# A change to a kernel

A Trainium2 kernel in raw Bass. Each change is traced through the code before it is run; then its result is given, and at the end why.

## The inputs

From the reference program:

~~~python
D_MODEL = 1024
BATCH = 1
SEQ = 256
DEPTH = 1
CHUNK = 64
Q_BLOCK = 128
EPS = 1e-6
FOX_HEADS = 4
FOX_DIM = 128
GDN_HEADS = 4
GDN_DK = 128
GDN_DV = 128
GDN_CONV = 4
SB_HEADS = 4
SB_DIM = 128
MEM_TOKENS = 256
MEM_HEADS = 4
MEM_DIM = 128
D_FF = 2816
FFN_CONV = 3
N_BRANCH = 3
FOX_W = FOX_HEADS * FOX_DIM
GDN_KW = GDN_HEADS * GDN_DK
GDN_VW = GDN_HEADS * GDN_DV
SB_W = SB_HEADS * SB_DIM
MEM_W = MEM_HEADS * MEM_DIM
IN_SPLITS = (
    FOX_W, FOX_W, FOX_W, FOX_HEADS,
    GDN_KW, GDN_KW, GDN_VW, GDN_HEADS, GDN_HEADS, GDN_VW,
    SB_W, SB_W, SB_W,
    N_BRANCH * D_MODEL,
)
N_IN = sum(IN_SPLITS)
D_MIX = D_MODEL
N_ATTN_HEADS = 8
ATTN_HEAD_DIM = 64
D_ATTN = N_ATTN_HEADS * ATTN_HEAD_DIM
D_POOL = D_MIX - D_ATTN
POOL_WINDOWS = (2, 4, 8, 16)
N_POOL_GROUPS = len(POOL_WINDOWS)
POOL_GROUP_DIM = D_POOL // N_POOL_GROUPS
D_IN = 3 * D_ATTN + D_POOL
MOBA_BLOCK = 256
MOBA_TOPK = 3
Q_CHUNK = 32
N_MEM = 256
XA_HEADS = 4
XA_HEAD_DIM = D_MODEL // XA_HEADS
def setup_inputs(seed=0):
    out = dict(first_inputs(seed))
    for name, value in second_inputs(seed + 1).items():
        if name != "x":
            out[name + "_2"] = value
    return out
def setup_inputs(seed=0):
    import zlib
    import numpy as np
    out = dict(_drawn_inputs(seed))
    spreads = {}
    factors = {'norm_mix': 3.277,
     'fox_qnorm': 8.0,
     'fox_knorm': 8.0,
     'gdn_onorm': 6.936,
     'gate_bias': 8.0,
     'norm_xq': 8.0,
     'norm_mem': 8.0,
     'mq_norm': 8.0,
     'mk_norm': 8.0,
     'norm_ffn': 12.602,
     'ffn_conv_b': 24.774,
     'ffn1_pre_g_2': 64.0,
     'ffn1_post_g_2': 64.0,
     'mix_pre_g_2': 48.081,
     'pool_scale_2': 56.432,
     'mix_post_g_2': 54.945,
     'xa_pre_g_2': 8.0,
     'mem_g_2': 6.633,
     'xa_post_g_2': 63.22,
     'ffn2_pre_g_2': 64.0,
     'ffn2_post_g_2': 64.0}
    for name, (base, spread) in spreads.items():
        noise = np.random.default_rng([zlib.crc32(name.encode()), seed]).standard_normal(out[name].shape)
        drawn = base * np.exp(spread * noise) if base else spread * noise
        out[name] = __import__('jax').numpy.asarray(drawn.astype(out[name].dtype))
    for name, factor in factors.items():
        out[name] = (out[name] * factor).astype(out[name].dtype)
    return out
~~~

## The kernel

This version passes the check below. Parts that the changes do not touch are left out, as marked.

~~~python
from contextlib import ExitStack
import numpy as np
import concourse.bass as bass
from concourse import mybir
F32 = mybir.dt.float32
F32R = mybir.dt.float32r
ALU = mybir.AluOpType
ACT = mybir.ActivationFunctionType
AX_X = mybir.AxisListType.X
P = 128
T = 256
NT = T // P
D = 1024
KD = D // P
HD = 128
NH = 4
DFF = 2816
KF = DFF // P
EPS = 1e-6
# ... lines 20 to 28 stand in the diff
    return PAIRS if name in ("norm_mem", "mem_g_2") else TURNS
FQ, FK, FV, FF = 0, 512, 1024, 1536
GQ = 1540
# ... lines 32 to 37 left out
def param_columns():
    col, n = {}, 0
    for name, rows in [("norm_mix", 8), ("norm_xq", 8), ("norm_mem", 8), ("norm_ffn", 8), ("ffn1_pre_g_2", 8),
                       ("mix_pre_g_2", 8), ("xa_pre_g_2", 8), ("mem_g_2", 8), ("ffn2_pre_g_2", 8),
# ... lines 42 to 51 left out
ROUGH = {"lo": 2.29, "hi": 1.92, "add": 1.23, "copy": 1.2, "cv_mul": 0.9, "cv_add": 2.2, "cv_silu": 0.63, "gated": 1.35,
         "ns": 1.06, "nr": 0.42, "nd": 0.66, "nh": 0.95, "nl": 0.48, "resid": 1.22, "gsig": 4.6, "gzs": 4.0, "tables": 1.5,
         "hn_sum": 0.86, "hn_sq": 0.63, "hn_r": 1.3, "hn_mul": 0.75,
         "rows0": 0.41, "rows0p": 1.3, "rows1": 1.3, "rows2": 2.4, "rows3": 5.3, "rows4": 0.9, "rows5": 0.42, "rows6": 0.5,
         "rows7": 0.7, "heads_apart": 2.2,
         "g_dec": 0.86, "g_mask": 1.3, "g_exp": 1.25, "g_kk": 1.8, "g_m": 2.4, "g_eye": 1.3, "g_turn": 1.8, "g_kb": 2.0,
         "g_vb": 1.0, "l_mask": 1.7, "l_u": 0.9, "l_uc": 0.63, "l_x": 1.8, "l_upd": 1.3, "g_uw": 1.8, "g_u": 0.6, "g_w": 0.63,
         "g_bc": 0.9, "g_egc": 0.63, "g_qg": 0.6, "r_ws": 0.9, "r_vn": 0.6, "r_o": 1.8, "r_oc": 0.35, "r_s": 1.1,
# ... lines 60 to 65 stand in the diff
        self.count = {"pe": 0, "act": 0, "dve": 0, "pool": 0}
        self.clock, self.ended = {"pe": 0.0, "act": 0.0, "dve": 0.0, "pool": 0.0}, {}
        self.norm_base, self.chunks, self.bank_read, self.bank_wait, self.ready, self.fresh = {}, [], {}, {}, {}, {}
        self.quartered = set()
    def add(self, engine, name, *args, behind=0.0):
        if name == "lo":
            behind = self.ended["hi", args[0]]
        elif name == "hi" and ("mm", args[0] - RING, 1) in self.ended:
            behind = self.ended["mm", args[0] - RING, 1]
        elif engine == "pe" and name in ("mm", "mma"):
# ... lines 76 to 81 stand in the diff
            if name == "mma" or ("mma", *args) in self.ended:
                cost /= 2
        self.clock[engine] = max(self.clock[engine], behind) + cost
        self.ended[(name, *args)] = self.clock[engine] + 0.12
        self.count[engine] += 1
        self.steps.append((engine, name, args))
        self.number[(name, *args)] = self.count[engine]
        self.engine[name] = engine
    def take(self, user, banks, reader):
        self.bank_wait[user] = [r for r in dict.fromkeys(self.bank_read.get(b) for b in banks) if r]
        for b in banks:
            self.bank_read[b] = reader
def build_chunks(w):
# ... lines 95 to 97 left out
    def cols(name, c0, x, banks, evac, **k):
        out.append(dict(kind="A", srcs=[((0, 256), kpn(w[name][:, c0:c0 + 256]))], x=x, banks=banks, evac=evac, **k))
# ... lines 100 to 103 left out
    def wide(name, c0, x, evac, banks=None, **k):
        out.append(dict(kind="W", srcs=[((0, 256), kpn(w[name][:, c0:c0 + 256]))], x=x, banks=banks or two_banks(), evac=evac, **k))
    def vals(name, c0, x, evac, banks=None, halves=(0, 1), **k):
        banks = banks or two_banks()
        for half in halves:
            out.append(dict(kind="V", half=half, srcs=[((0, 512), kpn(w[name][512 * half:512 * half + 512, c0:c0 + 512]))],
                            x=x, banks=banks, evac=evac if half else None, **k))
    def rows(name, n, x, evac, base, order=None):
        for nth, j in enumerate(order or range(n)):
            out.append(dict(kind="R", j=j, first=nth == 0, last=nth == n - 1,
                            srcs=[((0, 1024), kpn(w[name][256 * j:256 * j + 256, :]))],
                            x=x, banks=tuple(range(base, base + 4)), evac=evac if nth == n - 1 else None, name=name))
# ... lines 116 to 118 left out
    out.append(dict(kind="S", srcs=[((0, 8), kpn(w[win][:, GB:GB + 8])), ((8, 12), kpn(w[win][:, FF:FF + 4])),
# ... lines 120 to 132 left out
    for br in BRANCHES:
        name = ("w_oa", "w_ob", "w_oc")[br]
        for i in range(2):
            out.append(dict(kind="O", srcs=[((0, 512), kpn(w[name][:, 512 * i:512 * i + 512]))], x="y%d" % br, br=br,
                            i=i, banks=(2 * i, 2 * i + 1), evac="gated"))
    rows("w_out", 4, "x", "resid", 4)
    for i in range(2):
        wide("w_mkv", 256 * i, "m1", "add", ((2, 3), (0, 1))[i], to="mk", i=i)
    for i in range(2):
        wide("w_mq", 256 * i, "x", "add", ((2, 3), (0, 1))[i], to="mq", i=i)
    vals("w_mkv", 512, "m1", "vcopy", (6, 7), to="mv")
    def xa_k(i, banks=None):
        wide("xa_wkv_2", 256 * i, "m2", "add", banks, to="xk", i=i)
    def xa_v(i, banks=None):
        vals("xa_wkv_2", 1024 + 512 * i, "m2", "vcopy", banks, to="xv%d" % i)
# ... lines 148 to 185 left out
def build_plan(chunks):
    pl = Plan()
    pl.chunks = chunks
    n = len(chunks)
    side, late = [], []
    ready = {f"y{br}": [("yl", br)] for br in range(3)}
    for j in range(2):
        ready["ym", j] = [("ol", "mem", 2 * j), ("ol", "mem", 2 * j + 1)]
# ... lines 194 to 199 stand in the diff
                 "z_s": ("sk", 1), "z_o": ("sv", None)}.get(name) or (None, None)
        for c, ch in enumerate(chunks):
            if to and ch.get("to") == to and ch.get("i") == i and ch["evac"]:
                return pl.ended.get(("copy" if i is None else "add", c), 1e9)
        return 0.0
    def fits(chain):
        link_ = chain[0]
        ready_ = finished.get(id(chain), 0.0)
# ... lines 208 to 210 left out
        return ready_ <= pl.clock["pe"] + EARLY
    def hook(force=False):
        chosen = [chain for chain in side if chain and (force or fits(chain))]
        links = [chain.pop(0) for chain in chosen]
        for i in range(max((len(link_) for link_ in links), default=0)):
            for chain, link_ in zip(chosen, links):
                if i < len(link_):
                    finished[id(chain)] = place(link_[i], finished.get(id(chain), 0.0))
        side[:] = [chain for chain in side if chain]
    def place(s, behind=0.0):
        if callable(s):
# ... lines 222 to 228 stand in the diff
    def split(c):
        if c < n:
            pl.add("act", "hi", c)
            pl.add("dve", "lo", c)
    def mm(c, early=True, mid=(), keep=False):
        ch = chunks[c]
        if ch["x"][0] == "h":
            pl.ready[c] = [("fl", int(ch["x"][1]), ch["j"])]
        elif ch["x"] in ("x", "m1", "m2"):
            pl.ready[c], pl.fresh[c] = [], ready[ch["x"]]
            if ch["kind"] != "V" or ch["half"]:
                ready[ch["x"]] = None
        elif ch["kind"] == "R":
# ... lines 242 to 247 stand in the diff
        end = {"conv": ("cv_add", c), "vcopy": ("copy", c), "add": ("add", c),
               "rows": ("rows0",), "gated": ("gated", c), "resid": ("resid", c), "post": ("post2", c)}
        if ch["kind"] in "AWOS":
# ... lines 251 to 255 left out
        elif ch["kind"] == "V" and ch["half"] == 0:
            pl.take(("mm", c, 0), ch["banks"], ("copy", c + 1))
        elif ch["kind"] == "R" and ch["first"]:
            e = c
            while not chunks[e]["last"]:
# ... lines 261 to 270 left out
        if ev == "resid":
            pl.add("dve", "resid", c, 0)
            pl.add("act", "ns", norm_after(c), 0)
        elif ev == "post":
# ... lines 275 to 277 left out
        hook()
# ... lines 279 to 282 left out
        elif ev == "conv":
            pl.add("act", "cv_mul", c)
            pl.add("dve", "cv_add", c)
            late.append(("act", "cv_silu", c))
        elif ev == "vcopy":
            pl.add("act", "copy", c)
        elif ev == "add" and not keep:
            pl.add("dve", "add", c)
        elif ev == "gate":
            pl.add("dve", "ga", ch["f"], ch["i"])
            late.append(("act", "fs", ch["f"], ch["i"]))
        elif ev == "gated":
            pl.add("dve", "gated", c)
        elif ev == "resid":
            pl.add("dve", "resid", c, 1)
            pl.add("act", "nr", norm_after(c), 0)
            pl.add("act", "ns", norm_after(c), 1)
            pl.add("dve", "nd", norm_after(c), 0)
            pl.add("act", "nr", norm_after(c), 1)
            pl.add("dve", "nd", norm_after(c), 1)
        elif ev == "post":
            post(c, 1)
        elif ev == "ffn":
# ... lines 306 to 315 left out
        hook()
    def quarter(c, part):
        if side:
            pl.add("pe", "mma", c, part)
            hook()
            pl.quartered.add((c, part))
    def norm_after(c):
        return {"w_out": "norm_xq", "w_mo": "norm_ffn", "w_down": "ffn1_pre_g_2", "ffn1_w_down_2": "mix_pre_g_2",
# ... lines 324 to 331 left out
    def norm_scale(name, *ts):
        for t in ts or range(NT):
            pl.add("act", "ns", name, t)
            pl.add("act", "nr", name, t)
            pl.add("dve", "nd", name, t)
    def fill_and_turn(c, name, base):
        pl.add("act", "hi", c + LEAD)
        mm(c, early=False, keep=True)
        norm_turn(name, base)
        pl.add("dve", "add", c)
        pl.add("dve", "lo", c + LEAD)
    def norm_turn(name, base, into="x"):
        pl.norm_base[name] = base
        for j, ks in enumerate(turns(name)):
            pl.take(("nt", name, j), (base + j % 4,), ("nl", name, ks[-1]))
            pl.add("pe", "nt", name, j)
            pl.add("act", "nh", name, j)
            for k in ks:
                pl.add("dve", "nl", name, k)
        ready[into] = ("nl", name)
    def hn(*jobs):
        links = [[("act", "hn_sq", jobs[0])]]
        for n, job in enumerate(jobs):
            links.append([("pe", "hn_sum", job), ("act", "hn_r", job), ("dve", "hn_mul", job)]
                         + [("act", "hn_sq", after) for after in jobs[n + 1:n + 2]])
        return links
    def gdn(t):
        c = [[("pe", "g_dec", t), ("dve", "g_mask", t), ("act", "g_exp", t)],
# ... lines 360 to 365 left out
        c += [[("pe", "g_uw", t), ("dve", "g_u", t), ("act", "g_w", t)],
              [("pe", "g_bc", t), ("act", "g_egc", t), ("dve", "g_qg", t)]]
        for j in range(2):
# ... lines 369 to 388 stand in the diff
        return [[("pe", "z_s", h), ("act", "z_e", h), ("dve", "z_lk", h)],
                [("pe", "z_rc", h), ("dve", "z_w", h), ("act", "z_x", h)],
                [("pe", "z_o", h), ("act", "z_oc", h)]]
# ... lines 392 to 396 left out
    norm_turn("norm_mix", 4)
    split(1)
    pl.add("pool", "consts2")
    c = 0
    for _ in range(7):
# ... lines 402 to 411 stand in the diff
    a += hn("go0", "go1")
    side.append(a)
# ... lines 414 to 416 left out
    b += hn("fq0", "fq1", "fk0", "fk1")
    side.append(b)
# ... lines 419 to 426 stand in the diff
        mm(c)
        c += 1
    for h in range(NH):
        b += stick(h)
    for br in BRANCHES[:2]:
        b += [[("act", "yh", br), ("dve", "yl", br)]]
    if not any(chain is b for chain in side):
        side.append(b)
# ... lines 435 to 442 left out
    def blend(*qs):
        for q in qs:
            pl.add("dve", "mix", q)
            pl.add("act", "mixh", q)
            pl.add("dve", "mixl", q)
    for nth, br in enumerate(BRANCHES):
        pl.add("act", "gsig", br)
        mm(c)
        if nth == 0:
            pl.add("act", "yh", BRANCHES[2])
            pl.add("dve", "yl", BRANCHES[2])
# ... lines 454 to 463 left out
    blend(2, 3)
    norm_scale("norm_mem")
# ... lines 466 to 472 stand in the diff
    mm(c)
    fill_and_turn(c + 1, "norm_xq", 4)
    c += 2
    side.append(hn("mk0", "mk1"))
    pl.add("pool", "mem2_load")
    mm(c)
    norm_scale("mem_g_2")
    mm(c + 1)
# ... lines 481 to 494 stand in the diff
    mm(c)
    drain()
# ... lines 497 to 513 left out
    norm_turn("mix_pre_g_2", 4)
# ... lines 515 to 518 left out
    for g in range(4):
        pl.add("pool", "pl_win", g)
    mm(c + 2)
# ... lines 522 to 528 stand in the diff
    pl.take(("pl_mm",), (2, 3), ("pl_l",))
    mm(c, mid=[("pe", "pl_mm"), ("act", "pl_h"), ("dve", "pl_l")])
    c += 1
    for j in range(2):
        ready["y5", j] = [("ol", "moba", 4 * j + 2), ("ol", "moba", 4 * j + 3)]
        ready["y5", 2 + j] = [("pl_l",)]
# ... lines 535 to 543 left out
    c += 2
    norm_turn("xa_pre_g_2", 0)
    for i in range(4):
# ... lines 547 to 553 stand in the diff
        hook(True)
    mm(c)
    mm(c + 1)
# ... lines 557 to 561 left out
    norm_turn("ffn2_pre_g_2", 0)
# ... lines 563 to 567 left out
def two_blocks_kernel(nc, w, out):
# ... lines 569 to 571 left out
    with ExitStack() as fixed:
        def sb(name, shape, dt=F32, stack=fixed):
            return stack.enter_context(nc.sbuf_tensor(name, shape, dt))
# ... lines 575 to 578 left out
        xhl = sb("xhl", [P, KD, 2, T], F32R)
# ... lines 580 to 608 left out
        gq_ = sb("gq_", [P, NH, T], stack=r1)
# ... lines 610 to 618 left out
        gk_ = sb("gk_", [P, NH, T], stack=r1a)
        gv_ = sb("gv_", [P, NH, T], stack=r1a)
        gz_ = sb("gz_", [P, NH, T], stack=r1a)
        gM, gAT, gX, gY, gU, gMs0, gMs1, gKb, gVb, gKt, gS = (
# ... lines 623 to 688 left out
        pe_done, act_done, dve_done, pool_done = (sem(s) for s in ("pe_done", "act_done", "dve_done", "pool_done"))
# ... lines 690 to 694 left out
        def at(name, *args):
            return plan.number[(name, *args)]
        landed, used = [], [0] * RING
        for c, ch in enumerate(chunks):
            used[c % RING] += 16 * len(ch["srcs"])
            landed.append(used[c % RING])
        LOG_EXP = "natural_log_exp_and_others"
        last = {ch["name"]: c for c, ch in enumerate(chunks) if ch["kind"] == "R"}
        LAST_ROWS = {"norm_xq": last["w_out"], "norm_ffn": last["w_mo"], "ffn1_pre_g_2": last["w_down"],
                     "mix_pre_g_2": last["ffn1_w_down_2"], "xa_pre_g_2": last["w_out_2"], "ffn2_pre_g_2": last["xa_wo_2"]}
        NORM_BEFORE = {"norm_xq": "norm_mem", "mem_g_2": "norm_xq", "norm_ffn": "mem_g_2", "ffn1_pre_g_2": "norm_ffn"}
# ... lines 706 to 710 left out
        def chunk_of(to, i):
            return max(c for c, ch in enumerate(chunks)
                       if (ch.get("to") == to or ch["evac"] == to) and (i is None or ch.get("i") == i))
        def pair(f, i):
            cg, cu = (c for c, ch in enumerate(chunks) if ch.get("f") == f and ch.get("i") == i)
            return cg, cu
        def run(e, engine, steps):
            n = 0
            for eng, name, args in plan.steps:
                if eng != engine:
                    continue
                if n and engine != "pe" and name not in ("hi", "lo", "nl"):
                    e.wait_ge(DONE[engine], n)
                steps[name](*args)
# ... lines 725 to 733 left out
        BOTH = {"x": xhl, "m1": mhl, "m2": m2hl}
        XHL = {"x": (xh, xl), "m1": (mh, ml), "m2": (m2h, m2l), "ym": (y2h, y2l), "y5": (y5h, y5l),
# ... lines 736 to 738 left out
        NORM = {"norm_mix": (x, xh, xl), "norm_xq": (x, xh, xl), "norm_ffn": (x, xh, xl), "norm_mem": (memx, mh, ml),
                "ffn1_pre_g_2": (x, xh, xl), "mix_pre_g_2": (x, xh, xl), "xa_pre_g_2": (x, xh, xl),
                "ffn2_pre_g_2": (x, xh, xl), "mem_g_2": (memx, m2h, m2l)}
        TO = {"fq": fq_, "fk": fk_, "sq": sq_, "sk": sk_, "mk": mk_, "mq": mq_, "qk": qk_, "xk": xk_, "xq": qk_,
              "pin": pin, "gz": gz_, "gate": gates, "fv": fv_, "sv": sv_, "mv": mv_, "bv": bv_, "xv0": xv_[:, :, 0:512], "xv1": xv_[:, :, 512:1024]}
        def pcolumn(name, i=0):
            return pcol[:, COL[name] + i:COL[name] + i + 1]
# ... lines 746 to 753 stand in the diff
            HN[f"mq{i}"] = (mq_[:, s, :], S2[0], PT2[0], 4, pcolumn("mq_norm"), 1.0 / HD, 1.0, None)
            HN[f"mk{i}"] = (mk_[:, s, :], S2[0], PT2[0], 4, pcolumn("mk_norm"), 1.0 / HD, 1.0, None)
        HN_BEFORE = {}
        for jobs in (("gq0", "gk0", "gq1", "gk1", "go0", "go1"), ("fq0", "fq1", "fk0", "fk1"), ("mk0", "mk1", "mq0", "mq1")):
            HN_BEFORE |= dict(zip(jobs[1:], jobs))
        FACTOR = {"fox": 1.0, "mem": float(HD) ** -0.5, "moba": 64.0 ** -0.5, "xa": 256.0 ** -0.5}
        SLOPE = [2.0 ** (-(h + 1)) for h in range(8)]
        def lane(kind, h):
            l = 1 if kind == "fox" else h % 2
# ... lines 763 to 769 stand in the diff
            return slice(t * T, (t + 1) * T)
        def before(kind, h):
            d = 1 if kind == "fox" else 2
            return h - d if h >= d else None
        def values(kind, h):
            return {"fox": lambda: fv_[:, :, h * HD:(h + 1) * HD], "mem": lambda: mv_[:, :, h * HD:(h + 1) * HD],
                    "moba": lambda: bv_[:, :, h * 64:(h + 1) * 64], "xa": lambda: xv_[:, :, h * 256:(h + 1) * 256]}[kind]()
# ... lines 777 to 801 left out
        def _(pool):
# ... lines 803 to 864 left out
            def mem_load():
                pool.wait_ge(pe_done, at("mm", chunk_of("gated", 1) - 4, 1))
                pool.dma_start(memx[:, :, :], w["mem"].rearrange("(t p) d -> p t d", p=P)).then_inc(mem_in, 16)
                pool.memset(small[:, 60:61], 0.0).then_inc(pool_done, 1)
            def gain_load(i):
                if i:
                    pool.wait_ge(dve_done, at("post2", POSTS[i - 1], 1))
                else:
                    pool.wait_ge(dve_done, at("nl", "norm_ffn", KD - 1))
# ... lines 874 to 876 left out
            def mem2_load():
                pool.wait_ge(dve_done, at("nd", "norm_mem", 1))
# ... lines 879 to 892 left out
            def pl_win(g):
# ... lines 894 to 897 left out
                for l in range(g + 1):
                    s, nxt = 1 << l, win[:, l % 2, :]
# ... lines 900 to 906 left out
        def _(pe):
# ... lines 908 to 917 left out
            def multiply(c, part, quarters):
                ch = chunks[c]
                slot, (Xh, Xl), b = c % RING, XHL[ch["x"]], ch["banks"]
                if part == 0 and 0 in quarters:
                    pe.wait_ge(dve_done, at("lo", c))
                    for step in plan.ready[c]:
                        pe.wait_ge(DONE[plan.engine[step[0]]], at(*step))
                for t in () if 0 not in quarters else (part, 1) if ch["kind"] == "R" and part == 0 else (part,):
                    for step in plan.bank_wait.get(("mm", c, t), []):
                        pe.wait_ge(DONE[plan.engine[step[0]]], at(*step))
                n = width(ch)
                wh, wl = (t[slot][:, :].rearrange("p (k n) -> p k n", n=n) for t in (whi, wlo))
                if ch["kind"] in "SA":
# ... lines 931 to 936 left out
                    for k in ks:
                        if part == 0 and c in plan.fresh and plan.fresh[c]:
                            pe.wait_ge(dve_done, at(*plan.fresh[c], k))
                        for i, (a, v) in enumerate(((wh, Xh), (wh, Xl), (wl, Xh))):
                            ins = pe.matmul(o, a[:, k, cols_], v[:, k, :],
                                            start=(k == 0 and i == 0), stop=(k == KD - 1 and i == 2))
                elif ch["kind"] == "W":
                    both = BOTH[ch["x"]]
                    for k in [4 * part + 2 * q + i for q in quarters for i in range(2)]:
                        if c in plan.fresh and plan.fresh[c]:
                            pe.wait_ge(dve_done, at(*plan.fresh[c], k))
                        for m in range(2):
                            pe.matmul(bank(b[m]), wh[:, k, m * P:(m + 1) * P], both[:, k, :, :].rearrange("p a t -> p (a t)"),
                                      start=(k == 0), stop=(k == KD - 1), skip_group_check=True)
                        for m in range(2):
                            ins = pe.matmul(bank(b[m])[:, 0:T], wl[:, k, m * P:(m + 1) * P], Xh[:, k, :], start=False,
                                            stop=(k == KD - 1), skip_group_check=True)
                elif ch["kind"] == "O":
# ... lines 955 to 960 left out
                elif ch["kind"] == "V":
                    for kk in [2 * part + q for q in quarters]:
# ... lines 963 to 965 left out
                        for t in range(NT):
                            for i, (v, a) in enumerate(((Xh, wh), (Xh, wl), (Xl, wh))):
                                ins = pe.matmul(bank(b[t]), v[:, k, t * P:(t + 1) * P], a[:, kk, :],
                                                start=(k == 0 and i == 0), stop=(k == KD - 1 and i == 2))
                else:
                    if ch["name"] == "w_out" and part == 0:
                        pe.wait_ge(dve_done, at("mixl", ch["j"]))
# ... lines 973 to 983 left out
            def nt(name, j):
                src = xs1 if name == "norm_mix" else xs
                pe.wait_ge(dve_done, at("nd", name, 1))
                for step in plan.bank_wait[("nt", name, j)]:
                    pe.wait_ge(DONE[plan.engine[step[0]]], at(*step))
# ... lines 989 to 992 left out
            def rows0p():
# ... lines 994 to 998 left out
            def rows6():
# ... lines 1000 to 1004 left out
                        ins = pe.transpose(bank(4)[:, o:o + 4], row[:, t * P:(t + 1) * P], ident[0:4, 0:4])
                ins.then_inc(pe_done, 1)
# ... lines 1007 to 1014 stand in the diff
                    pe.wait_ge(dve_done, at("r_s", 1, 1))
                elif job in HN_BEFORE:
# ... lines 1017 to 1023 stand in the diff
                    pe.wait_ge(dve_done, at("r_s", 0, 1))
                pe.wait_ge(dve_done, at("heads_apart"))
                s = slice(t * P, (t + 1) * P)
# ... lines 1027 to 1032 stand in the diff
                for h in range(NH):
                    ins = pe.matmul(bank(5)[:, h * P:(h + 1) * P], gk_[:, h, s], gq_[:, h, s], start=True, stop=True)
                ins.then_inc(pe_done, 1)
            def g_turn(t):
                pe.wait_ge(dve_done, at("g_m", t))
                s = slice(t * P, (t + 1) * P)
                for b, src in ((4, gk_), (5, gv_)):
# ... lines 1040 to 1064 left out
            def g_uw(t):
                pe.wait_ge(dve_done, at("l_upd", t, 5))
                for h in range(NH):
                    pe.matmul(bank(4)[:, h * P:(h + 1) * P], gY[:, h, :], gVb[:, h, :], start=True, stop=True)
                for h in range(NH):
                    ins = pe.matmul(bank(5)[:, h * P:(h + 1) * P], gKb[:, h, :], gY[:, h, :], start=True, stop=True)
# ... lines 1071 to 1085 left out
            def r_o(t, j):
# ... lines 1087 to 1091 left out
                for h in range(NH):
                    o = bank(5)[:, h * CH:(h + 1) * CH]
                    pair_ = ((gS[:, h, :], gq_[:, h, s]), (gMs0[r, h, :], gAT[r, h, r]))
                    for i, (a, v) in enumerate(pair_ if h % 2 == 0 else pair_[::-1]):
                        pe.matmul(o, a, v, start=(i == 0), stop=(i == 1))
                for h in range(NH):
                    ins = pe.matmul(bank(4)[:, h * P:(h + 1) * P], gKt[r, h, :], gMs0[r, h, :], start=True, stop=True)
                ins.then_inc(pe_done, 1)
# ... lines 1100 to 1113 stand in the diff
                    pe.wait_ge(act_done, at("copy", chunk_of("mv", None)))
                elif kind == "moba":
                    pe.wait_ge(dve_done, at("add", chunk_of("qk", 2 + h // 4)))
                else:
                    pe.wait_ge(dve_done, at("add", chunk_of("xq", h)))
                for t in range(NT):
                    q = slice(t * P, (t + 1) * P)
                    o, keys = bank(b)[:, span(kind, t)], slice(0, (t + 1) * P)
                    if kind == "fox":
# ... lines 1123 to 1125 left out
                    elif kind == "mem":
                        ins = pe.matmul(o, mq_[:, h, q], mk_[:, h, :], start=True, stop=True)
                    elif kind == "moba":
# ... lines 1129 to 1134 left out
            def pt(kind, h):
                s_, pt_, b0, b, *_ = lane(kind, h)
                pe.wait_ge(dve_done, at("pn", kind, h))
# ... lines 1138 to 1146 stand in the diff
                            if kb <= t:
                                o = slice((kb + t) * P, (kb + t + 1) * P)
                                ins = pe.transpose(bank(b)[:, o], s_[:, o], ident[:, :])
# ... lines 1150 to 1153 left out
            def pv(kind, h):
                s_, pt_, b, *_ = lane(kind, h)
                b = out_bank(kind, h)
                pe.wait_ge(act_done, at("pc", kind, h))
                if kind in ("mem", "xa", "moba", "fox"):
                    pe.wait_ge(act_done, at("copy", chunk_of({"mem": "mv", "xa": "xv1", "moba": "bv", "fox": "fv"}[kind], None)))
                v = values(kind, h)
                r0 = 64 * (h % 2) if kind == "moba" else 0
                for m in range(2 if kind == "xa" else 1):
                    width_ = 64 if kind == "moba" else P
                    o = bank(b)[r0:r0 + width_, m * T:(m + 1) * T]
                    for kb in range(2):
                        a = v[:, kb, m * P:m * P + width_]
                        if kb and kind in ("fox", "moba"):
# ... lines 1168 to 1171 left out
            def z_s(h):
                if h:
                    pe.wait_ge(act_done, at("z_oc", h - 1))
                else:
                    pe.wait_ge(act_done, at("oc", "fox", NH - 1))
# ... lines 1177 to 1186 left out
            def z_o(h):
                pe.wait_ge(act_done, at("z_x", h))
                pe.wait_ge(act_done, at("copy", chunk_of("sv", None)))
                pe.matmul(bank(6)[:, 0:T], sv_[:, 0, h * HD:(h + 1) * HD], S1[:, 0:T], start=True, stop=False)
                pe.matmul(bank(6)[:, P:T], sv_[:, 1, h * HD:(h + 1) * HD], S1[:, T:T + P], start=False, stop=True).then_inc(pe_done, 1)
            def pl_mm():
                pe.wait_ge(pool_done, at("pl_win", 3))
                pe.wait_ge(pw_in, 16)
                for step in plan.bank_wait[("pl_mm",)]:
                    pe.wait_ge(DONE[plan.engine[step[0]]], at(*step))
# ... lines 1197 to 1201 left out
        def _(act):
# ... lines 1203 to 1216 left out
            def ns(name, t):
# ... lines 1218 to 1228 left out
                if name in NORM_BEFORE:
                    act.wait_ge(pe_done, at("nt", NORM_BEFORE[name], len(turns(NORM_BEFORE[name])) - 1))
                act.activation(junk[:, t, :], src[:, t, :], ACT.Square, accum_out=ms[:, t:t + 1]).then_inc(act_done, 1)
            def nr(name, t):
# ... lines 1233 to 1235 left out
            def nh(name, j):
                act.wait_ge(pe_done, at("nt", name, j))
# ... lines 1238 to 1241 left out
            def rows2():
                act.wait_ge(dve_done, at("rows1"))
# ... lines 1244 to 1252 left out
            def cv_mul(c):
# ... lines 1254 to 1260 left out
            def cv_silu(c):
                i = chunks[c]["i"]
                act.wait_ge(dve_done, at("cv_add", c))
# ... lines 1264 to 1282 left out
            def hn_sq(job):
                dst, sq, rr, b, *_ = HN[job]
                if job[0] in "fm":
                    act.wait_ge(dve_done, at("add", chunk_of(job[:2], int(job[2]))))
                act.activation(mat(sq), dst, ACT.Square).then_inc(act_done, 1)
            def hn_r(job):
                dst, sq, rr, b, g, inv, f, gate = HN[job]
                act.wait_ge(pe_done, at("hn_sum", job))
                if job in HN_BEFORE:
                    act.wait_ge(dve_done, at("hn_mul", HN_BEFORE[job]))
# ... lines 1293 to 1298 left out
            def g_kb(t):
                act.wait_ge(pe_done, at("g_turn", t))
                act.wait_ge(dve_done, at("rows7"))
# ... lines 1302 to 1314 left out
            def r_oc(t, j):
                act.wait_ge(pe_done, at("r_o", t, j))
                s = slice(t * P + j * CH, t * P + (j + 1) * CH)
                act.activation(gq_[:, :, s], bank(5)[:, 0:NH * CH].rearrange("p (h e) -> p h e", h=NH), ACT.Copy).then_inc(act_done, 1)
            def ex(kind, h):
                s_, pt_, b, b2, nm, rs, rc = lane(kind, h)
                act.wait_ge(dve_done, at("sm", kind, h))
                f = FACTOR[kind]
                if before(kind, h) is not None:
                    act.wait_ge(pe_done, at("pt", kind, before(kind, h)))
# ... lines 1325 to 1329 left out
            def pc(kind, h):
                s_, pt_, b0, b, *_ = lane(kind, h)
                act.wait_ge(pe_done, at("pt", kind, h))
                if before(kind, h) is not None:
                    act.wait_ge(pe_done, at("pv", kind, before(kind, h)))
                n = span(kind, 1).stop
                act.activation(pt_[:, 0:n], bank(b)[:, 0:n], ACT.Copy).then_inc(act_done, 1)
            def oc(kind, h):
                b = out_bank(kind, h)
                act.wait_ge(pe_done, at("pv", kind, h))
# ... lines 1340 to 1349 left out
            def z_e(h):
# ... lines 1351 to 1353 left out
                else:
                    act.wait_ge(pe_done, at("pv", "fox", NH - 1))
# ... lines 1356 to 1367 left out
            def yh(br):
                act.wait_ge(pe_done, at("z_o", NH - 1))
                act.wait_ge(dve_done, at("hn_mul", "fk1"))
                if br == 1:
                    act.wait_ge(dve_done, at("hn_mul", "go1"))
                act.activation(ybh[br][:, :, :], (fq_, gq_, sq_)[br][:, :, :], ACT.Copy).then_inc(act_done, 1)
            def mixh(q):
                act.wait_ge(dve_done, at("mix", q))
# ... lines 1376 to 1401 left out
            def post1(c, t):
                act.wait_ge(pe_done, at("mm", c, t))
                act.wait_ge(pe_done, at("nt", LAST_NORM[c], len(TURNS) - 1))
# ... lines 1405 to 1415 left out
        def _(dve):
# ... lines 1417 to 1424 left out
            def params_c():
                dve.wait_ge(pe_done, at("params"))
                link(dve.tensor_copy(pcol[:, :], bank(3)[:, 0:3 * P]))
                dve.tensor_scalar(gsc, pcolumn("fox_qnorm"), float(HD) ** -0.5, None, ALU.mult).then_inc(dve_done, 1)
            def nd(name, t):
                dst = xs1 if name == "norm_mix" else xs
                dve.wait_ge(act_done, at("nr", name, t))
                dve.tensor_scalar(dst[:, t, :], NORM[name][0][:, t, :], rn[:, t:t + 1], None, ALU.mult).then_inc(dve_done, 1)
            def nl(name, k):
                dve.wait_ge(act_done, at("nh", name, turn_of(name, k)))
# ... lines 1435 to 1439 left out
            def rows1():
                dve.wait_ge(pe_done, at("rows0p"))
# ... lines 1442 to 1465 left out
            def rows7():
                dve.wait_ge(pe_done, at("rows6"))
                dve.memset(gS[:, :, :], 0.0)
                dve.tensor_copy(gcols[:, :, :, :].rearrange("p a b c -> p (a b c)"), bank(4)[:, 0:24]).then_inc(dve_done, 1)
            def heads_apart():
# ... lines 1471 to 1474 left out
            def cv_add(c):
                i = chunks[c]["i"]
                dve.wait_ge(act_done, at("cv_mul", c))
# ... lines 1478 to 1486 left out
            def hn_mul(job):
                dst, sq, rr, b, g, inv, f, gate = HN[job]
                dve.wait_ge(act_done, at("hn_r", job))
# ... lines 1490 to 1495 left out
            def g_mask(t):
                dve.wait_ge(pe_done, at("g_dec", t))
# ... lines 1498 to 1501 left out
            def g_m(t):
                dve.wait_ge(pe_done, at("g_kk", t))
                dve.wait_ge(act_done, at("g_exp", t))
                dve.wait_ge(dve_done, at("rows7"))
# ... lines 1506 to 1529 left out
            def g_qg(t):
                dve.wait_ge(act_done, at("g_egc", t))
                s = slice(t * P, (t + 1) * P)
                dve.tensor_tensor(gq_[:, :, s], gq_[:, :, s], gX[:, :, :], ALU.mult).then_inc(dve_done, 1)
# ... lines 1534 to 1544 left out
            def sm(kind, h):
                s_, pt_, b, b2, nm, rs, rc = lane(kind, h)
                dve.wait_ge(pe_done, at("sc", kind, h))
                if before(kind, h) is not None:
                    dve.wait_ge(pe_done, at("pt", kind, before(kind, h)))
# ... lines 1550 to 1564 left out
            def pn(kind, h):
                s_, pt_, b, b2, nm, rs, rc = lane(kind, h)
                dve.wait_ge(act_done, at("ex", kind, h))
# ... lines 1568 to 1571 left out
            def ol(kind, h):
                b = out_bank(kind, h)
                dve.wait_ge(act_done, at("oc", kind, h))
# ... lines 1575 to 1599 left out
            def yl_(br):
                dve.wait_ge(act_done, at("yh", br))
                dve.tensor_tensor(ybl[br][:, :, :], (fq_, gq_, sq_)[br][:, :, :], ybh[br][:, :, :], ALU.subtract).then_inc(dve_done, 1)
# ... lines 1603 to 1613 left out
            def mix(q):
                g = [gates[:, 8 * br + 2 * q:8 * br + 2 * q + 2, :] for br in (0, BRANCHES[0], BRANCHES[2])]
                dve.tensor_tensor(g[0], g[1], g[2], ALU.add).then_inc(dve_done, 1)
            def mixl(q):
                dve.wait_ge(act_done, at("mixh", q))
# ... lines 1619 to 1623 left out
            def post0(c, t):
                dve.wait_ge(act_done, at("post1", c, t))
                dve.wait_ge(pe_done, at("nt", LAST_NORM[c], len(TURNS) - 1))
# ... lines 1627 to 1703 left out
~~~

## The check

Each version is built for the chip and then run in the instruction-level simulator with its race detector on. The run must end, and the outputs must be finite and agree with the reference within bounds. A version can fail by a data race, a semaphore race, a deadlock, NaN or inf, wrong values, a read of memory that it has not written, or a refusal by the build. The simulator fills memory that was never written with NaN and refuses most reads of bytes that still belong to an earlier tile.

## Change 1, to the kernel above

~~~diff
--- before.py
+++ after.py
@@ -20,9 +20,10 @@
 NEG = -1e30
 CH = 64
 RING = 3
-EARLY = 0.2
+EARLY = 0.8
 LEAD = 2
 BRANCHES = (2, 0, 1)
+AHEAD = ('fox', 'mem', 'xa', 'moba')
 TURNS = ((0,), (1, 2), (3, 4), (5, 6), (7,))
 PAIRS = ((0, 1), (2, 3), (4, 5), (6, 7))
 def turns(name):
@@ -60,6 +61,8 @@
          "sc": 1.3, "sm": 1.4, "ex": 0.85, "pn": 0.8, "pt": 0.7, "pc": 0.5, "pv": 0.7, "oc": 0.4, "ol": 0.45,
          "z_s": 0.7, "z_e": 2.1, "z_lk": 1.3, "z_rc": 0.9, "z_w": 0.9, "z_x": 0.5, "z_o": 0.7, "z_oc": 0.35,
          "yh": 1.06, "yl": 1.1, "mix": 0.69, "mixh": 0.63, "mixl": 0.69, "nt": 0.9, "pl_mm": 1.7, "pl_h": 1.4, "pl_l": 1.7}
+BEHIND = {"nd": "nr", "nh": "nt", "cv_add": "cv_mul", "cv_silu": "cv_add", "yl": "yh", "mixh": "mix", "mixl": "mixh",
+          "hn_sum": "hn_sq"}
 class Plan:
     def __init__(self):
         self.steps, self.number, self.engine = [], {}, {}
@@ -76,6 +79,12 @@
             behind = self.ended["lo", args[0]]
         elif name in ("add", "copy", "cv_mul", "gated", "rows0", "resid"):
             behind = max(end_ for key_, end_ in self.ended.items() if key_[0] == "mm")
+        elif name in BEHIND:
+            behind = max(behind, self.ended.get((BEHIND[name], *args), 0.0))
+        if name == "ns" and args[0] == "mem_g_2":
+            behind = self.ended["nd", "norm_mem", 1] + 9.0
+        if name == "nl":
+            behind = max(end_ for key_, end_ in self.ended.items() if key_[0] == "nh")
         cost = ROUGH.get(name, 0.3)
         if name in ("mm", "mma"):
             cost = 0.7 if self.chunks[args[0]]["kind"] == "S" else 2.83
@@ -194,6 +203,10 @@
     begins, finished = {}, {}
     def input_of(step):
         engine, name, *args = step
+        if name == "hn_sum" and args[0] == "mk0":
+            return pl.ended.get(("nl", "norm_xq", KD - 1), 1e9)
+        if name == "g_dec":
+            return pl.ended.get(("heads_apart",), 1e9)
         to, i = {"hn_sq": (str(args[0])[:2], int(str(args[0])[2:] or 0)) if name == "hn_sq" else None,
                  "sc": {"moba": ("qk", 2 + args[1] // 4), "xa": ("xq", args[1])}.get(args[0]) if name == "sc" else None,
                  "pv": ({"moba": "bv", "fox": "fv", "mem": "mv", "xa": "xv1"}[args[0]], None) if name == "pv" else None,
@@ -222,7 +235,7 @@
             s()
             return max(pl.clock.values())
         pl.add(*s, behind=max(behind, min(input_of(s), 1e8)))
-        return pl.ended[tuple(s[1:])]
+        return behind if s[0] == "pool" else pl.ended[tuple(s[1:])]
     def drain():
         while side:
             hook(True)
@@ -242,6 +255,8 @@
             pl.ready[c] = ready[ch["x"], ch["j"]]
         else:
             pl.ready[c] = ready[ch["x"]]
+        while any(step not in pl.number for step in pl.ready[c]) and side:
+            hook(True)
         if early:
             split(c + LEAD)
         ev = ch["evac"]
@@ -369,20 +384,15 @@
             c += [[("pe", "r_ws", t, j), ("dve", "r_vn", t, j)],
                   [("pe", "r_o", t, j), ("act", "r_oc", t, j), ("dve", "r_s", t, j)]]
         return c
-    def attend(kind, h):
-        lane = kind, h
-        return [[("pe", "sc", *lane), ("dve", "sm", *lane), ("act", "ex", *lane), ("dve", "pn", *lane)],
-                [("pe", "pt", *lane), ("act", "pc", *lane)],
-                [("pe", "pv", *lane), ("act", "oc", *lane)] + ([] if kind == "fox" else [("dve", "ol", *lane)])]
-    def moba_links(heads):
-        links = [[("pe", "sc", "moba", heads[0]), ("dve", "sm", "moba", heads[0]), ("act", "ex", "moba", heads[0])],
-                 [("dve", "pn", "moba", heads[0])]]
+    def heads_of(kind, heads):
+        links = [[("pe", "sc", kind, heads[0]), ("dve", "sm", kind, heads[0]), ("act", "ex", kind, heads[0])],
+                 [("dve", "pn", kind, heads[0])]]
         for h, nxt in zip(heads, heads[1:] + [None]):
-            turn_ = [("pe", "pt", "moba", h), ("act", "pc", "moba", h)]
-            out_ = [("pe", "pv", "moba", h), ("act", "oc", "moba", h), ("dve", "ol", "moba", h)]
+            turn_ = [("pe", "pt", kind, h), ("act", "pc", kind, h)]
+            out_ = [("pe", "pv", kind, h), ("act", "oc", kind, h)] + ([("dve", "ol", kind, h)] if kind != "fox" else [])
             if nxt is not None:
-                turn_ = [turn_[0], ("pe", "sc", "moba", nxt), turn_[1], ("dve", "sm", "moba", nxt), ("act", "ex", "moba", nxt)]
-                out_.insert(1, ("dve", "pn", "moba", nxt))
+                turn_ = [turn_[0], ("pe", "sc", kind, nxt), turn_[1], ("dve", "sm", kind, nxt), ("act", "ex", kind, nxt)]
+                out_.insert(1, ("dve", "pn", kind, nxt))
             links += [turn_, out_]
         return links
     def stick(h):
@@ -402,10 +412,10 @@
         mm(c)
         c += 1
     pl.add("act", "tables", "rows")
-    a = [[("pe", "rows0p"), ("dve", "rows1")],
+    side.append([[("pe", "rows0p"), ("dve", "rows1")],
          [("act", "rows2"), ("dve", "rows3")], [("act", "rows4"), ("dve", "rows5")],
-         [("pe", "rows6"), ("dve", "rows7"), ("dve", "heads_apart")]]
-    b = []
+         [("pe", "rows6"), ("dve", "rows7"), ("dve", "heads_apart")]])
+    a, b = [], []
     a += hn("gq0", "gk0", "gq1", "gk1")
     for t in range(2):
         a += gdn(t)
@@ -419,8 +429,7 @@
     mm(c)
     mm(c + 1)
     c += 2
-    for h in range(NH):
-        b += attend("fox", h)
+    b += heads_of("fox", list(range(NH)))
     if not any(chain is b for chain in side):
         side.append(b)
     for _ in range(6):
@@ -466,7 +475,9 @@
     ready["x"] = ("mixl",)
     mm(c, early=False)
     mm(c + 1)
-    side.append([[lambda: norm_turn("norm_mem", 0, "m1")]])
+    turn_m1 = [[lambda: norm_turn("norm_mem", 0, "m1")]]
+    side.append(turn_m1)
+    finished[id(turn_m1)] = pl.ended["nd", "norm_mem", 1]
     mm(c + 2)
     mm(c + 3)
     c += 4
@@ -481,14 +492,15 @@
     c += 2
     drain()
     side.append(hn("mq0", "mq1"))
-    turn_m2 = [[], [], [lambda: norm_turn("mem_g_2", 0, "m2")]]
+    turn_m2 = [[lambda: norm_turn("mem_g_2", 0, "m2")]]
     side.append(turn_m2)
+    finished[id(turn_m2)] = pl.ended["nd", "mem_g_2", 1]
     mm(c)
     mm(c + 1)
     c += 2
     drain()
     for lane in range(2):
-        side.append(attend("mem", lane) + attend("mem", lane + 2))
+        side.append(heads_of("mem", [lane, lane + 2]))
     mm(c)
     mm(c + 1)
     c += 2
@@ -522,7 +534,7 @@
     mm(c + 3)
     c += 4
     for lane in range(2):
-        side.append(moba_links([lane, lane + 2, lane + 4, lane + 6]))
+        side.append(heads_of("moba", [lane, lane + 2, lane + 4, lane + 6]))
     for _ in range(3):
         mm(c)
         c += 1
@@ -547,7 +559,7 @@
         mm(c)
         c += 1
         if i < 2:
-            side.append(attend("xa", i) + attend("xa", i + 2))
+            side.append(heads_of("xa", [i, i + 2]))
     for j in range(4):
         ready["y5", j] = [("ol", "xa", j)]
     while any(("ol", "xa", 1) == s[1:] for chain in side for link_ in chain for s in link_):
@@ -746,8 +758,8 @@
         HN = {}
         for i in range(2):
             s = slice(2 * i, 2 * i + 2)
-            HN[f"gq{i}"] = (gq_[:, s, :], gKb, gVb, 4, None, 1.0, float(HD) ** -0.5, None)
-            HN[f"gk{i}"] = (gk_[:, s, :], gKb, gVb, 4, None, 1.0, 1.0, None)
+            HN[f"gq{i}"] = (gq_[:, s, :], gKb, gVb, 7, None, 1.0, float(HD) ** -0.5, None)
+            HN[f"gk{i}"] = (gk_[:, s, :], gKb, gVb, 7, None, 1.0, 1.0, None)
             HN[f"go{i}"] = (gq_[:, s, :], gKb, gVb, 4, pcolumn("gdn_onorm"), 1.0 / HD, 1.0, gz_[:, s, :])
             HN[f"fq{i}"] = (fq_[:, s, :], S1, PT1, 6, gsc, 1.0 / HD, 1.0, None)
             HN[f"fk{i}"] = (fk_[:, s, :], S1, PT1, 6, pcolumn("fox_knorm"), 1.0 / HD, 1.0, None)
@@ -763,7 +775,7 @@
             s, pt = {"fox": (S1, PT1), "mem": (S2[l], PT2[l])}.get(kind, (S5[l], PT5[l]))
             return s, pt, 4 + 2 * l, 5 + 2 * l, nmx[l], rsm[l], rrc[l]
         def out_bank(kind, h):
-            return lane(kind, h)[3 if kind == "moba" else 2]
+            return lane(kind, h)[3 if kind in AHEAD else 2]
         def span(kind, t):
             if kind in ("fox", "moba"):
                 return (slice(0, P), slice(P, P + T))[t]
@@ -1007,8 +1019,6 @@
             def hn_sum(job):
                 dst, sq, rr, b, *_ = HN[job]
                 pe.wait_ge(act_done, at("hn_sq", job))
-                if job == "gq0":
-                    pe.wait_ge(dve_done, at("rows7"))
                 if job == "mk0":
                     pe.wait_ge(dve_done, at("nl", "norm_xq", KD - 1))
                 if job == "go0":
@@ -1017,7 +1027,7 @@
                     pe.wait_ge(dve_done, at("hn_mul", HN_BEFORE[job]))
                 pe.matmul(bank(b), ones[:, :], flat(sq[:]), start=True, stop=True).then_inc(pe_done, 1)
             def g_dec(t):
-                pe.wait_ge(dve_done, at("hn_mul", "gk1"))
+                pe.wait_ge(dve_done, at("rows7"))
                 pe.wait_ge(pool_done, at("consts2"))
                 if t:
                     pe.wait_ge(act_done, at("r_oc", 0, 1))
@@ -1027,6 +1037,7 @@
                 pe.matmul(per_head(bank(4)), gdec[:, s], picks[:, :, s], start=True, stop=True).then_inc(pe_done, 1)
             def g_kk(t):
                 pe.wait_ge(dve_done, at("g_mask", t))
+                pe.wait_ge(dve_done, at("hn_mul", "gk1"))
                 s = slice(t * P, (t + 1) * P)
                 for h in range(NH):
                     pe.matmul(bank(4)[:, h * P:(h + 1) * P], gk_[:, h, s], gk_[:, h, s], start=True, stop=True)
@@ -1100,14 +1111,15 @@
             def sc(kind, h):
                 s_, pt_, b, *_ = lane(kind, h)
                 p = before(kind, h)
-                if p is not None and kind == "moba":
-                    pe.wait_ge(dve_done, at("sm", kind, p))
+                if p is not None and kind in AHEAD:
+                    pe.wait_ge(*((dve_done, at("sm", kind, p)) if kind in ("fox", "moba") else (act_done, at("ex", kind, p))))
                 elif p is not None:
                     pe.wait_ge(act_done, at("oc", kind, p))
                     if kind != "fox":
                         pe.wait_ge(dve_done, at("ol", kind, p))
                 if kind == "fox":
                     pe.wait_ge(dve_done, at("hn_mul", "fk1"))
+                    pe.wait_ge(dve_done, at("hn_mul", "gk1"))
                     pe.wait_ge(dve_done, at("heads_apart"))
                 elif kind == "mem":
                     pe.wait_ge(dve_done, at("hn_mul", "mq1"))
@@ -1138,9 +1150,10 @@
                 p = before(kind, h)
                 if p is not None:
                     pe.wait_ge(act_done, at("pc", kind, p))
-                    if kind == "moba":
+                    if kind in AHEAD:
                         pe.wait_ge(act_done, at("oc", kind, p))
-                        pe.wait_ge(dve_done, at("ol", kind, p))
+                        if kind != "fox":
+                            pe.wait_ge(dve_done, at("ol", kind, p))
                 for kb in range(2):
                     for t in range(NT):
                         if kind in ("fox", "moba"):
~~~

### Trace

1. Hunks in order.
- `EARLY` goes from 0.2 to 0.8; `AHEAD` is new and names all four attention kinds.
- `BEHIND` and the `Plan.add` edits alter estimated clocks only, and so the placement order.
- `input_of` gains cases for `hn_sum mk0` and `g_dec`. `place` returns `behind` for pool steps.
- `mm` force-hooks side chains until the steps in `pl.ready[c]` are placed.
- `attend` and `moba_links` become `heads_of` for fox, mem, moba and xa.
- The rows steps become a side chain of their own, parallel to chain `a`.
- `turn_m1` and `turn_m2` get `finished` times.
- `HN gq*`/`gk*` move from bank 4 to bank 7.
- `out_bank` becomes `lane[3]` for all kinds: fox 7, the others 5 or 7.
- Waits move: `hn_sum gq0` loses `rows7`; `g_dec` swaps `hn_mul gk1` for `rows7`; `g_kk` gains `hn_mul gk1`; fox `sc` gains `hn_mul gk1`; `sc` and `pt` take the AHEAD forms.

2. Clock edits. `nl` takes a max over `nh` keys; `norm_turn` adds `nh` before any `nl`, so the set is never empty. `ns mem_g_2` reads `ended["nd","norm_mem",1]`, and `norm_scale("norm_mem")` comes earlier. `BEHIND` uses `.get`. No key is missing.

3. `heads_of("fox",[0,1,2,3])`, placement by hand: sc0, sm0, ex0 | pn0 | pt0, sc1, pc0, sm1, ex1 | pv0, pn1, oc0 | pt1, sc2, pc1, sm2, ex2 | pv1, pn2, oc1 | and at the end pt3, pc3 | pv3, oc3. Does a wait point forward? sc1 waits on sm0; sm1 and ex1 on pt0; pn1 on ex1; pt1 on pn1, pc0 and oc0; pc1 on pv0. All are placed earlier, so each queue follows one topological order within the chain.

4. Bank 6 under fox. sc1 overwrites it after waiting only for `sm 0`. Might `ex 0` still be reading it? The ex body is left out. On PE, sc1 stands behind pt0, which waits on `pn 0`, which waits on `act_done, at("ex", kind, h)`. The wait at the head of PE's queue therefore covers ex0 in either case. For mem and xa, `ex p` is also named outright.

5. Bank 7 under fox. pt0 writes, pc0 reads, and pv0 waits `at("pc", kind, h)` before writing columns 0 to 255. oc0 reads after pv0, and pt1 waits `at("oc", kind, p)`. For mem and xa, `ol` also reads the output bank, and pt waits on it under `if kind != "fox"`. xa's pv fills 512 columns, one whole bank; its two groups run one after the other, so a second start clears no open sum.

6. SBUF reuse. ex1 writes S1 only after `pt 0`; `pc 1` writes PT1 only after `pv 0`. nmx, written by sm1, was last read by ex0, which is before pn0 and pt0; sm1 waits on pt0. All of these are closed.

7. mem lanes. Heads 0, 2 use banks 4, 5 and heads 1, 3 use 6, 7. Banks 6 and 7 held the mv projection, which `copy` reads on ACT; mem's `sc` waits on `at("copy", chunk_of("mv", None))`. Bank 4 held `hn mq`; `sc` waits on `hn_mul mq1`. All four `ol mem` stand in `ready["ym", j]` for the next rows.

8. HN gq/gk in bank 7. Earlier users: norm_mix's turn j=3 (4 + 3 = 7), read by nh and nl. `hn_sum gq0` waits for `hn_sq gq0`, an ACT step behind the conv steps, whose cv_adds follow the x projections that needed nl. The old reason for `rows7`, bank 4 read by rows7, has gone with the bank. Later users: fox's pt in bank 7 comes after sc, which waits on the new `hn_mul gk1`. The banks of the S chunk are in left-out lines.

9. `g_dec`. Bank 4 is last read by `rows7`, now waited on. It reads `gdec`; does it still wait for heads_apart? The context below `at("r_s", 0, 1)` keeps `pe.wait_ge(dve_done, at("heads_apart"))` before the matmul. gk_ is first needed at `g_kk`, with its new wait. `g_kk` also reuses bank 4 after `g_mask`. gKb and gVb, the hn scratch, are consumed by hn_sum and by the hn_mul steps that precede g_mask on DVE.

10. Order between chains. Could `g_dec` be placed on PE before rows6? `input_of` returns 1e9 until heads_apart has ended, and `fits` then declines. Fox's sc0 needs `gk1` and `heads_apart`: rows is four links and a's hn five, both appended before b, whose own hn takes five links before sc0. The rough rows costs total about 15, against b's hn of about 3.5 a link. The order holds by margin and not by a guard.

11. xa, the sharpest case. After xq chunk 0, chain 0 is appended. In mm of xq 1, the hooks can place sc0 and pn0. In mm of xq 2, the hook between part 0 and part 1 meets `[pt0, sc2, pc0, sm2, ex2]`, where sc2 is second. sc2 waits on `add` of xq 2, which needs mm part 1, still behind it on PE: a deadlock if placed there. `input_of` gives 1e9 for it, since the `("xq", args[1])` chunk has not ended. Whether `fits` consults every step of the link or only the first lies in lines 208 to 210, left out. The printed hn links put `("act","hn_sq", after)` last, and `input_of` has a case for it, which serves most purpose if all steps are consulted. Open on the page, leaning closed.

12. Forced hooks in `mm`. For y chunks, chains a and b have all their projections placed by then; for `ym`, mq and mv are placed; for y5 under moba, qk and bv come before; for xa, the rows come after all four xq. The loop also stops when `side` is empty.

13. `turn_m1`. The m1 chunk reads `ready["m1"]`, set only when the lambda runs. It is appended after two w_out chunks and has two more, about 11 units of PE time, for `nd norm_mem` to come within 0.8 of PE. Probable; the exact clocks rest on left-out lines. `turn_m2` is forced by `drain()`.

14. Weighing. Every changed bank and buffer closes on a printed wait. Two open spots remain: sc2 of xa inside a link (a hang) and the timing of turn_m1 (a builder error). The riskiest new access is pv into the bank that pt and pc share, closed by `pc` before pv and by `oc`/`ol` before the next pt. The forecast is a pass, with deadlock the leading alternative.

Verdict before the run: it passes the check (chance of passing: 73 in 100).

### Result

The version passed the check.

## Why change 1 passed

A near version deadlocked:

~~~text
DeadlockException: Deadlock detected!
simulate(): machine quiescent with 7 timeline(s) still parked — deadlock:
  Core 0: ACT waits for PE, PE waits for DVE, DVE waits for ACT.
  Core 0: ACT is stuck at I-8652 (Activation, kernel.py:1354): pe_done (Sem100) is 269 and must be >= 271. PE I-3184 (Matmult, kernel.py:989) would add 1, but comes 6 instructions after I-3178, where PE is stuck; 342 more instructions would add to it.
  Core 0: PE is stuck at I-3178 (EventSemaphore, just before kernel.py:989): dve_done (Sem102) is 224 and must be >= 225. DVE I-10576 (TensorTensor, kernel.py:1593) would add 1, but DVE is stuck at it; 367 more instructions would add to it.
[cut]
~~~

From that version to this one:

~~~diff
--- before.py
+++ after.py
@@ -256,4 +256,6 @@
         else:
             pl.ready[c] = ready[ch["x"]]
+        while any(step not in pl.number for step in pl.ready[c]) and side:
+            hook(True)
         if early:
             split(c + LEAD)
~~~

The easiest break is a chunk that multiplies the output of an attention chain. `mm` stores the steps it needs, for example `ready["ym", j] = [("ol", "mem", 2 * j), ("ol", "mem", 2 * j + 1)]`, and the PE waits for their numbers through `for step in plan.ready[c]`. These numbers are looked up when code is emitted, so a step placed later than the chunk still gets one. Then `pv` sits behind the chunk on PE, while the chunk waits for the `ol` that needs that `pv`: a cycle.

This version places the missing steps first: `while any(step not in pl.number for step in pl.ready[c]) and side:` with `hook(True)`, before `mm` adds any multiply of the chunk.

The near version differs only by these lines. Its message shows the cycle: PE waits for `dve_done` 225, DVE is stuck at the TensorTensor that would add it, and ACT waits for `pe_done` 271 while it stands at 269, with the next addition behind the stuck PE. Likely these are a row chunk, `ol` and `oc`, and likely of the mem heads; the message names no step. That DVE waits for ACT fits `at("oc", kind, h)` in `ol`, and that ACT waits for PE fits `at("pv", kind, h)` in `oc`.

The rule comes from the code: a wait must name a step placed earlier in an order that all engines follow.

On a chip. No chip run of this version is shown, and a pass in the simulator leaves that open.

The trace in hindsight. The forecast was right, but the trace only partly reached the reason. Step 12 met the loop and remarked that it "also stops when `side` is empty"; it never asked what happens without it. Step 7 listed the four `ol mem` as needed by the rows without asking whether they are placed first.

Step 14 claims more than the trace had shown: "Every changed bank and buffer closes on a printed wait". Step 8 left the S chunk's banks to left-out lines, and step 10 let an order hold "by margin and not by a guard".

Steps 8, 10, 11 and 13 rest partly on left-out lines; "`fits` then declines" in step 10 is a guess about them. The pass shows that the hang of step 11 and the builder error of step 13 do not occur in this plan.

To carry over. When a planner places side chains by estimated time, check that every step a chunk waits for is placed before the chunk itself, and look for the line that forces it; a step number that exists at emission does not show this.
